# A change to a kernel

A Trainium2 kernel in raw Bass. Each change is traced through the code before it is run; then its result is given, and at the end why.

## The inputs

From the reference program:

~~~python
D_MODEL = 1024
BATCH = 1
SEQ = 256
DEPTH = 2
N_MIXERS = 2
N_RWKV_LAYERS = (DEPTH + 1) // 2
N_DSA_LAYERS = DEPTH // 2
N_META = 16
D_FF = 2816
NORM_EPS = 1e-6
HEAD_DIM = 64
ROPE_DIM = HEAD_DIM // 4
ROPE_THETA = 500000.0
RWKV_HEADS = D_MODEL // HEAD_DIM
D_DECAY_LORA = 64
D_AAA_LORA = 64
D_GATE_LORA = 160
RWKV_LN_EPS = 64e-5
ATT_HEADS = D_MODEL // HEAD_DIM
ATT_KV_HEADS = 4
ATT_GROUP = ATT_HEADS // ATT_KV_HEADS
IDX_HEADS = 8
IDX_DIM = 64
TOPK_MAX = 256
Q_BLOCK = 128
ATT_Q_W = ATT_HEADS * HEAD_DIM
ATT_KV_W = ATT_KV_HEADS * HEAD_DIM
IDX_Q_W = IDX_HEADS * IDX_DIM
ATT_SPLITS = (ATT_Q_W, ATT_Q_W + ATT_KV_W, ATT_Q_W + 2 * ATT_KV_W,
              ATT_Q_W + 2 * ATT_KV_W + IDX_Q_W, ATT_Q_W + 2 * ATT_KV_W + IDX_Q_W + IDX_DIM)
ATT_IN_W = ATT_Q_W + 2 * ATT_KV_W + IDX_Q_W + IDX_DIM + IDX_HEADS
DEPTH_2 = 1
HEAD_DIM_A = 64
N_HEADS_A = 8
WIDTH_A = N_HEADS_A * HEAD_DIM_A
DILATED_BRANCHES = ((128, 1), (512, 4), (2048, 16))
N_HEADS_B = 8
def setup_inputs(seed=0):
    out = dict(first_inputs(seed))
    for name, value in second_inputs(seed + 1).items():
        if name != "x":
            out[name + "_2"] = value
    return out
def setup_inputs(seed=0):
    import zlib
    import numpy as np
    out = dict(_drawn_inputs(seed))
    spreads = {}
    factors = {'rk_w1': 3.436,
     'rk_w2': 3.603,
     'rk_k_k': 3.227,
     'rk_lnx_g': 2.735,
     'at_q_g': 8.0,
     'at_k_g': 8.0,
     'norm_mix_g_2': 3.861,
     'qnorm_a_g_2': 8.0,
     'knorm_a_g_2': 7.873,
     'cq_norm_g_2': 8.0,
     'ckv_norm_g_2': 7.044,
     'qnorm_b_g_2': 8.0,
     'knorm_b_g_2': 8.0,
     'norm_ffn_g_2': 4.856}
    for name, (base, spread) in spreads.items():
        noise = np.random.default_rng([zlib.crc32(name.encode()), seed]).standard_normal(out[name].shape)
        drawn = base * np.exp(spread * noise) if base else spread * noise
        out[name] = __import__('jax').numpy.asarray(drawn.astype(out[name].dtype))
    for name, factor in factors.items():
        out[name] = (out[name] * factor).astype(out[name].dtype)
    return out
~~~

## The kernel

This version passes the check below. Parts that the changes do not touch are left out, as marked.

~~~python
import math
from contextlib import ExitStack, contextmanager
import numpy as np
import concourse.bass as bass
from concourse import mybir
F32 = mybir.dt.float32
F32R = mybir.dt.float32r
I32 = mybir.dt.int32
ALU = mybir.AluOpType
ACT = mybir.ActivationFunctionType
AX = mybir.AxisListType
D = 1024
KC = D // 128
# ... lines 14 to 24 left out
BLK = 96
CH = 32
NCH = 9
NB = 3
TP = NB * BLK
# ... lines 30 to 46 left out
U0, G0, UN, GN, UW = {}, {}, {}, {}, {}
_u = _g = 0
for _name, _n, _m, _w in STAGES:
    U0[_name], G0[_name], UN[_name], GN[_name], UW[_name] = _u, _g, _n, _m, _w
# ... lines 51 to 53 left out
RAW = 4
# ... lines 55 to 70 left out
def shape_constants():
# ... lines 72 to 74 left out
    half = np.arange(128) // 64
# ... lines 76 to 135 left out
class Link:
    def __init__(self, eng, sem):
        self.eng, self.sem, self.n, self.i, self.per = eng, sem, 0, None, 0
    def value(self):
        return self.n if self.i is None else self.i * self.per + self.n
    def do(self, ins):
        ins.then_inc(self.sem, 1)
        self.n += 1
    def sync(self):
        self.eng.wait_ge(self.sem, self.value())
    def __call__(self, ins):
        self.do(ins)
        self.sync()
    @contextmanager
    def loop(self, times, per):
        first = self.n
        with self.eng.Fori(0, times) as i:
            self.i, self.per = i, per
            yield i
            assert self.n - first == per, f"steps {self.n - first}, not {per}"
        self.i = None
        self.n = first + per * times
# ... lines 158 to 184 left out
def build(nc, t):
    ctx = ExitStack()
    with ctx:
        used = [0]
        class Region:
            def __init__(self, start):
                self.here = start
            def __call__(self, name, shape, dtype=F32):
                size = 4 * int(np.prod(shape[1:]))
                x = nc.alloc_sbuf_tensor_at(name, shape, dtype, offset=self.here)
                self.here += (size + 31) // 32 * 32
                used[0] = max(used[0], self.here)
                return x
# ... lines 198 to 203 stand in the diff
        h = keep("h", [128, KC, T])
        ident = keep("ident", [128, 128])
        ones = keep("ones", [128, 128])
        bo64 = keep("bo64", [128, 128])
        vec = keep("vec", [128, NVEC])
        ss = keep("ss", [128, T])
        rstd = keep("rstd", [128, T])
# ... lines 211 to 234 left out
        outt = ff("outt", [128, KC, SEQ])
        rk = Region(after_x1)
        hn = rk("hn", [128, KC, T])
        xx = rk("xx", [128, KC, T])
# ... lines 239 to 244 stand in the diff
        gh = rk("gh", [80, 2, T])
        gh_h = rk("gh_h", [80, 2, T], F32R)
        gh_l = rk("gh_l", [80, 2, T], F32R)
        wend = rk("wend", [128, KC, NCH])
        first = rk("first", [128, KC, NCH])
        R_ = rk("R_", [128, KC, TP])
        K_ = rk("K_", [128, KC, TP])
        V_ = rk("V_", [128, KC, TP])
        A_ = rk("A_", [128, KC, TP])
        B_ = rk("B_", [128, KC, TP])
        w_at = rk.here
        W_ = rk("W_", [128, KC, TP])
        masks = rk("masks", [128, 10, BLK])
# ... lines 258 to 260 left out
        r2 = Region(after_x1)
        wst = r2("wst", [128, KC, TP])
        Wc = r2("Wc", [128, KC, TP])
        ktmp = Region(after_x0)("ktmp", [128, KC, TP])
        kden = Region(arena)("kden", [128, KC, T])
        sc = Region(arena)
        U_ = sc("U_", [96, NB, 512])
# ... lines 268 to 289 stand in the diff
        vt = ds_("vt", [96, NB, 256])
        rot_a = ds_("rot_a", [128, 128])
        cs_a = ds_("cs_a", [128, 2, T])
        cap = ds_("cap", [128, 2, T])
# ... lines 294 to 297 left out
        m8 = ds_("m8", [128, 8])
# ... lines 299 to 338 left out
        PS = ctx.enter_context(nc.psum_tensor("PS", [128, 8, 512], F32))
        s_raw = [sem(f"raw_arrived{i}") for i in range(RAW)]
        s_hi = sem("hi_split")
        s_lo = sem("lo_split")
# ... lines 343 to 357 left out
        s_dve, s_act, s_pool = sem("dve_step"), sem("act_step"), sem("pool_step")
        s_h0 = sem("h_arrived")
        s_const = sem("constants_arrived")
        s_rkc = sem("scan_masks_arrived")
# ... lines 362 to 366 left out
        s_part = sem("part_of_unit")
        s_wa, s_dec = sem("decay_and_a_drained"), sem("decay_ready")
        s_kk, s_kksq, s_kkm, s_kkr = sem("kk_made"), sem("kk_squared"), sem("kk_summed"), sem("kk_root")
        s_rkr, s_bonm, s_bon = sem("bonus_products"), sem("bonus_summed"), sem("bonus_made")
# ... lines 371 to 377 stand in the diff
        s_sam, s_sau, s_dsm, s_s = sem("sa_product"), sem("sa_made"), sem("state_product"), sem("state_made")
        s_ysm, s_yse, s_ym, s_yc = sem("ys_product"), sem("ys_added"), sem("intra_product"), sem("y_added")
        s_mum, s_yc2, s_ysq, s_vm = sem("y_mean"), sem("y_centred"), sem("y_squared"), sem("y_var_sum")
        s_bv, s_bvr = sem("y_var"), sem("y_root")
# ... lines 382 to 397 left out
        after = {"f0": None, "f1": "f2", "f2": None, "f3": None}
        gain = {"f0": norm_col(0, 0), "f1": norm_col(0, 2), "f2": norm_col(1, 0), "f3": norm_col(1, 2)}
        def hv(n, a, b=None):
            b = a + 1 if b is None else b
# ... lines 402 to 407 stand in the diff
            link = Link(sp, None)
            r_arrived, r_split = sp.alloc_register("arrived"), sp.alloc_register("split")
            sp.dma_start(h[:, :, :], t["h0"]).then_inc(s_h0, 16)
            for dst, name in ((ident, "ident"), (ones, "ones"), (bo64, "bo64"), (vec, "vec")):
                sp.dma_start(dst[:, :], t[name]).then_inc(s_const, 16)
            def load(name):
                src, w, u0 = t["w_" + name], UW[name], U0[name]
                def body(us, i):
                    for u in us:
                        U = u0 + u
                        arrived, split = val(16 * (U // RAW), i, 16), val(2 * (U - RAW + 1), i, 8)
                        s = src[u] if i is None else src[bass.ds(i * 4 + u, 1)].rearrange("o p w -> (o p) w")
                        if i is not None:
# ... lines 421 to 426 stand in the diff
                        sp.dma_start(raw[U % RAW][:, 0:w], s).then_inc(s_raw[U % RAW], 16)
                turns(link, UN[name], 4, 0, body, RAW - u0 if u0 < RAW else 0)
            for name, *_ in STAGES:
                load(name)
            sp.wait_ge(s_free, G0["b_ff2"] + 8)
            sp.dma_start(t["out"], outt[:, :, :]).then_inc(s_out, 16)
            sp.wait_ge(s_out, 16)
# ... lines 434 to 439 stand in the diff
                    for u in us:
                        U = u0 + u
                        for q, part in enumerate(halves(w)):
                            pool.wait_ge(s_hi, val(2 * U + q + 1, i, 8))
                            if U >= SPL:
                                pool.wait_ge(s_unit, val(2 * (U - SPL) + q + 1, i, 8))
                            nc.gpsimd.tensor_tensor(wlo[U % SPL][:, part], raw[U % RAW][:, part],
# ... lines 447 to 452 stand in the diff
            for hd in range(16):
                e, g = hd % 2, hd // 4
                for b in range(2):
                    nk = META + 128 * (b + 1)
                    rows = slice(64 * e, 64 * e + 64)
                    vb = [(vt[0:min(BLK, nk - BLK * j), j, g * 64:g * 64 + 64], BLK * j, min(BLK, nk - BLK * j))
                          for j in range(-(-nk // BLK))]
# ... lines 460 to 509 left out
        def _(pe):
            link = Link(pe, None)
            mm = nc.tensor.matmul
# ... lines 513 to 520 left out
            def norm_sum(name, n):
                pe.wait_ge(s_ssa, 8 * (N0[name] + 1))
                mm(PS[:, 6, 0:n], ones[:, :], ss[:, 0:n], start=True, stop=True).then_inc(s_nmm, 1)
            def project(name, n, b, x, norm=None, straight=0):
                def body(us, i):
                    for u in us:
                        U, G = U0[name] + u, G0[name] + u
                        for mi in range(2):
                            pe.wait_ge(s_lo, val(2 * U + mi + 1, i, 8))
# ... lines 530 to 546 left out
            def project_down(name, n, hh, hl, stride, nk, ready):
                half = nk // 2
# ... lines 549 to 596 left out
            def attention(which):
                jobs, j0 = JOBS[which]
                for j in range(len(jobs) + 3):
                    if j < len(jobs):
# ... lines 601 to 603 left out
                        mm(PS[:, j % 2, 0:x["nk"]], x["q"], x["k"], start=True, stop=True).then_inc(s_lgm, 1)
# ... lines 605 to 630 left out
            pe.wait_ge(s_lo, 2 * U + 2)
# ... lines 632 to 639 left out
            pe.wait_ge(s_lo, 2 * U + 2)
# ... lines 641 to 649 left out
            pe.wait_ge(s_lo, 2 * U + 2)
# ... lines 651 to 660 left out
            for c in range(KC):
                if c >= 2:
                    pe.wait_ge(s_kkr, c - 1)
                mm(PS[:, 4 + c % 2, 0:T], bo64[:, :], ktmp[:, c, 0:T], start=True, stop=True).then_inc(s_kkm, 1)
            for c in range(KC):
                pe.wait_ge(s_rkr, c + 1)
# ... lines 667 to 741 stand in the diff
                    if ch:
                        pe.wait_ge(s_s, 8 * half + ch)
                        for p, e in heads:
                            last = mm(PS[r, 3 + e, p * 64:p * 64 + 64],
                                      A_[64 * e:64 * e + 64, 4 * half + p, ch * CH:ch * CH + CH],
                                      S_[ch % 2][64 * e:64 * e + 64, p * 64:p * 64 + 64], start=True, stop=True)
                        last.then_inc(s_sam, 1)
                    if ch < NCH - 1:
                        if ch:
                            pe.wait_ge(s_sau, 8 * half + ch)
# ... lines 752 to 756 left out
                    if ch:
                        if ch > 2:
                            pe.wait_ge(s_yse, 8 * half + ch - 2)
# ... lines 760 to 765 left out
                pe.wait_ge(s_sau, 8 * half + 8)
                for p in range(4):
                    if p >= 2:
                        pe.wait_ge(s_yc, 4 * half + p - 1)
# ... lines 770 to 775 left out
            for c in range(KC):
                if c == 0:
                    pe.wait_ge(s_yc, KC)
                if c >= 2:
                    pe.wait_ge(s_yc2, c - 1)
                mm(PS[:, 4 + c % 2, 0:T], bo64[:, :], K_[:, c, 0:T], start=True, stop=True).then_inc(s_mum, 1)
            for c in range(KC):
# ... lines 783 to 785 left out
                mm(PS[:, 6 + c % 2, 0:T], bo64[:, :], A_[:, c, 0:T], start=True, stop=True).then_inc(s_vm, 1)
            U = U0["g2"]
            pe.wait_ge(s_lo, 2 * U + 2)
# ... lines 789 to 807 left out
            pe.wait_ge(s_lo, 2 * U + 2)
# ... lines 809 to 916 left out
        def _(dve):
# ... lines 918 to 1055 left out
                        step(v.tensor_tensor_reduce(lg[:, c % 2, 0:nk], PS[:, j % 2, 0:nk], x["add"], x["scale"],
                                                    NEG * 100, ALU.add, ALU.max, amx[:, c:c + 1]))
# ... lines 1058 to 1073 left out
            def drain2(name, u, dst, rows=slice(0, 128), n=T):
                U, G = U0[name] + u, G0[name] + u
                dve.wait_ge(s_unit, 2 * (U + 1))
                v.tensor_copy(dst, PS[rows, bank(G):bank(G) + 2, 0:n]).then_inc(s_free, 1)
# ... lines 1078 to 1093 left out
            dve.wait_ge(s_ssa, 8 * N0["rk"] + 8)
# ... lines 1095 to 1101 left out
            def mix(s, which):
# ... lines 1103 to 1107 left out
                if s >= 2:
                    dve.wait_ge(s_unit, 2 * U0[("rk_k", "rk_v", "lora_wa", "lora_g")[s - 2]])
# ... lines 1110 to 1118 left out
            for u in range(4):
                drain2("rk_k", u, K_[:, 2 * u:2 * u + 2, 0:T])
            mix(3, 1)
            for u in range(4):
                drain2("rk_v", u, V_[:, 2 * u:2 * u + 2, 0:T])
# ... lines 1124 to 1137 left out
            for m in range(KC):
# ... lines 1139 to 1141 left out
                else:
                    dve.wait_ge(s_unit, 2 * (U0["wa2"] + 1))
                v.tensor_scalar(W_[:, m, 0:T], PS[:, bank(G), 0:T], col(VEC["w0"] + m), None, ALU.add).then_inc(s_wa, 1)
                v.tensor_scalar(a_g[:, m, :], PS[:, bank(G) + 1, 0:T], col(VEC["a0"] + m), None, ALU.add).then_inc(s_free, 1)
            for c in range(KC):
                v.tensor_scalar(A_[:, c, 0:T], K_[:, c, 0:T], col(VEC["k_k"] + c), None, ALU.mult).then_inc(s_kk, 1)
# ... lines 1148 to 1167 left out
            step(v.scalar_tensor_tensor(A_[:, :, 1:TP], A_[:, :, 1:TP], -1.0, Wc[:, :, 0:TP - 1], ALU.mult, ALU.mult))
            step(v.tensor_copy(A_[:, :, 0:TP:CH], first[:, :, :]))
            step(v.tensor_tensor(R_[:, :, :], R_[:, :, :], Wc[:, :, :], ALU.mult))
            step(v.reciprocal(Wc[:, :, :], Wc[:, :, :]))
            step(v.tensor_tensor(B_[:, :, :], B_[:, :, :], Wc[:, :, :], ALU.mult))
            step(v.tensor_tensor(K_[:, :, :], K_[:, :, :], Wc[:, :, :], ALU.mult))
            for c in range(KC):
                dve.wait_ge(s_bonm, c + 1)
# ... lines 1176 to 1230 stand in the diff
                dve.wait_ge(s_yv, 4 * half + 4)
                for ch in range(NCH):
                    b, r = ch // 3, slice(CH * (ch % 3), CH * (ch % 3) + CH)
                    if ch:
                        dve.wait_ge(s_sam, 8 * half + ch)
                        us = U_[r, b, :].rearrange("s (p e i) -> s e p i", e=2, i=64)
                        v.tensor_tensor(us, us, PS[r, 3:5, 0:256].rearrange("s e (p i) -> s e p i", i=64),
                                        ALU.add).then_inc(s_sau, 1)
                    if ch < NCH - 1:
# ... lines 1240 to 1247 left out
                        dve.wait_ge(s_dsm, 8 * half + ch + 1)
                        v.tensor_tensor(new[:, :], add, PS[:, 5, 0:256], ALU.add).then_inc(s_s, 1)
                        dve.wait_ge(s_s, 8 * half + ch + 1)
                    if ch:
                        dve.wait_ge(s_ysm, 8 * half + ch)
# ... lines 1253 to 1255 left out
                dve.wait_ge(s_yse, 8 * half + 8)
                for p in range(4):
                    dve.wait_ge(s_ym, 4 * half + p + 1)
                    c = 4 * half + p
                    v.tensor_tensor(K_[:, c, :], K_[:, c, :], PS[:, p % 2, 0:TP], ALU.add).then_inc(s_yc, 1)
            dve.wait_ge(s_yc, KC)
# ... lines 1262 to 1265 left out
            for c in range(KC):
                dve.wait_ge(s_vm, c + 1)
                v.tensor_scalar(B_[:, c, 0:T], PS[:, 6 + c % 2, 0:T], 1 / HD, LN_EPS, ALU.mult, ALU.add).then_inc(s_bv, 1)
# ... lines 1269 to 1278 left out
            for g in range(4):
# ... lines 1280 to 1282 left out
                else:
                    dve.wait_ge(s_unit, 2 * (U0["g2"] + 1))
                v.tensor_tensor(V_[:, 2 * g:2 * g + 2, 0:T], PS[:, bank(G):bank(G) + 2, 0:T],
                                R_[:, 2 * g:2 * g + 2, 0:T], ALU.mult).then_inc(s_free, 1)
            dve.wait_ge(s_free, G0["g2"] + 4)
# ... lines 1288 to 1298 left out
            for name, c0 in (("at_q", 0), ("at_k", 8), ("at_qi", 12), ("at_tail", 16)):
                for u in range(UN[name]):
                    drain2(name, u, rawq[:, c0 + 2 * u:c0 + 2 * u + 2, :])
# ... lines 1302 to 1304 left out
            v.tensor_copy(vt[0:T - 2 * BLK, 2, :], PS[0:T - 2 * BLK, bank(G) + 1, 0:256]).then_inc(s_free, 1)
# ... lines 1306 to 1312 left out
            for b in range(2):
                nk = META + 128 * (b + 1)
                for hd in range(8):
                    n = b * 8 + hd
                    dve.wait_ge(s_rl, n + 1)
                    if hd == 0:
                        ins = v.tensor_scalar(score[:, b, 0:nk], rel[:, n % 2, 0:nk], wit[:, b, 0:1], None, ALU.mult)
                    else:
                        ins = v.scalar_tensor_tensor(score[:, b, 0:nk], rel[:, n % 2, 0:nk], wit[:, b, hd:hd + 1],
                                                     score[:, b, 0:nk], ALU.mult, ALU.add)
                    ins.then_inc(s_ra, 1)
                    dve.wait_ge(s_ra, n + 1)
            for b in range(2):
                nk = META + 128 * (b + 1)
                step(v.tensor_tensor(taken[0][:, b, 0:nk], score[:, b, 0:nk], cap[:, b, 0:nk], ALU.min))
                for rnd in range(TOPK // 8):
                    src, dst = taken[rnd % 2][:, b, 0:nk], taken[(rnd + 1) % 2][:, b, 0:nk]
# ... lines 1330 to 1373 left out
            for k in range(8):
                dve.wait_ge(s_csq, k + 1)
                n = 0 if k < 6 else 1
                if k in (0, 6):
                    ins = v.tensor_copy(bt[:, n, :], csq[:, k, :])
                else:
                    ins = v.tensor_tensor(bt[:, n, :], bt[:, n, :], csq[:, k, :], ALU.add)
# ... lines 1381 to 1437 left out
        def _(act):
# ... lines 1439 to 1441 left out
            def f(out, in_, func, **kw):
                return a.activation(out, in_, func, **kw)
# ... lines 1444 to 1479 left out
            def residual(name, n, w, units, norm, split):
                def body(js, i):
                    for j in js:
# ... lines 1483 to 1494 left out
                        for q in range(w if split else 0):
# ... lines 1496 to 1498 left out
                            f(xh[0][:, o, 0:n].rearrange("p o n -> p (o n)"), xg[:, j % 2, q, 0:n], ACT.Copy).then_inc(s_xh, 1)
                turns(step, 8 // w, 4, 0, body)
            def split_input(name, b, made, n, chunks=range(KC)):
                for k in chunks:
                    act.wait_ge(s_xm, XM0[name] + k + 1)
                    f(xh[b][:, k, 0:n], made(k), ACT.Copy).then_inc(s_xh, 1)
            def head_norms(which):
                tiles = [x for x in TILES[which] if x["norm"]]
                c0 = NT0[which]
# ... lines 1508 to 1519 left out
            def attention(which):
                jobs, j0 = JOBS[which]
                for j in range(len(jobs) + 4):
# ... lines 1523 to 1530 left out
                    if 0 <= j - 2 < len(jobs):
# ... lines 1532 to 1536 left out
                        if which == "at":
                            short = x["v"][-1][2]
                            f(pts[0:BLK, c % 2, 0:nv - 1, :], PS[0:BLK, 2 + c % 2, 0:(nv - 1) * 128].rearrange(
                                "p (n q) -> p n q", q=128), ACT.Copy).then_inc(s_act, 1)
                            step.n += 1
                            f(pts[0:short, c % 2, nv - 1, :], PS[0:short, 2 + c % 2, (nv - 1) * 128:nv * 128],
                              ACT.Copy).then_inc(s_pte, 1)
                        else:
                            f(pts[:, c % 2, 0:nv, :], PS[:, 2 + c % 2, 0:nv * 128].rearrange("p (n q) -> p n q", q=128),
                              ACT.Copy).then_inc(s_pte, 1)
                    if 0 <= j - 3 < len(jobs):
# ... lines 1548 to 1550 left out
                        f(xh[1][r, x["head"] // 2, 128 * x["b"]:128 * x["b"] + 128], PS[r, 4 + c % 2, 0:128],
                          ACT.Copy).then_inc(s_oh, 1)
            act.dma_start(masks[:, :, :], t["scan"].rearrange("p (k s) -> p k s", s=BLK)).then_inc(s_rkc, 16)
            hi(0)
            act.wait_ge(s_h0, 16)
            for m in range(KC):
# ... lines 1557 to 1560 left out
                f(xh[0][:, m, :], xg[:, (m // 2) % 2, m % 2, :], ACT.Copy).then_inc(s_xh, 1)
# ... lines 1562 to 1564 left out
            def mixed(s):
                if s >= 2:
                    act.wait_ge(s_unit, 2 * U0[("rk_k", "rk_v", "lora_wa", "lora_g")[s - 2]])
# ... lines 1568 to 1580 left out
            f(lh_h[:, :], lh[:, :], ACT.Copy).then_inc(s_lhh, 1)
# ... lines 1582 to 1585 left out
            f(gh_h[:, :, :], gh[:, :, :], ACT.Copy).then_inc(s_ghh, 1)
# ... lines 1587 to 1589 left out
            act.wait_ge(s_free, G0["wa2"] + KC)
            step(f(a_g[:, :, :], a_g[:, :, :], ACT.Sigmoid))
            f(W_[:, :, 0:T], W_[:, :, 0:T], ACT.Exp, scale=-math.exp(-0.5)).then_inc(s_dec, 1)
            act.wait_ge(s_kk, KC)
            f(ktmp[:, :, 0:T], A_[:, :, 0:T], ACT.Square).then_inc(s_kksq, 1)
# ... lines 1595 to 1617 stand in the diff
                f(A_[:, c, 0:T], R_[:, c, 0:T], ACT.Square).then_inc(s_ysq, 1)
            act.wait_ge(s_bv, KC)
            f(B_[:, :, 0:T], B_[:, :, 0:T], ACT.Sqrt).then_inc(s_bvr, 1)
            hi(U0["g2"] + 1)
            for k in range(KC):
                act.wait_ge(s_free, G0["g2"] + k // 2 + 1)
                f(xh[1][:, k, :], V_[:, k, 0:T], ACT.Copy).then_inc(s_xh, 1)
# ... lines 1625 to 1629 left out
            for dst, name in ((rot_a[:, :], "rot_a"), (cs_a[:, :, :], "cs_a"), (cap[:, :, :], "cap")):
                src = t[name] if name == "rot_a" else t[name].rearrange("p (c n) -> p c n", c=2)
                act.dma_start(dst, src).then_inc(s_dsc, 16)
# ... lines 1633 to 1648 left out
            for dst, name in ((causal, "causal"), (rot_b, "rot_b"), (freq, "freq"), (distt, "dist")):
                act.dma_start(dst[:, :], t[name]).then_inc(s_bc, 16)
            act.dma_start(relb[:, :, :], t["relb"]).then_inc(s_bc, 16)
            act.dma_start(posi[:, :], t["pos"].broadcast_to([128, SEQ])).then_inc(s_bc, 16)
# ... lines 1653 to 1708 left out
def layout(inp):
# ... lines 1710 to 1723 left out
    g2 = np.zeros((1, 128, 2, D), np.float32)
# ... lines 1725 to 1771 left out
~~~

## The check

Each version is built for the chip and then run in the instruction-level simulator with its race detector on. The run must end, and the outputs must be finite and agree with the reference within bounds. A version can fail by a data race, a semaphore race, a deadlock, NaN or inf, wrong values, a read of memory that it has not written, or a refusal by the build. The simulator fills memory that was never written with NaN and refuses most reads of bytes that still belong to an earlier tile. The race detector takes semaphore waits and drains, with what follows from them, as order. Queue order serves between TensorE's matmuls and transposes, except in the row-tile case below; on another engine it does not order a compute instruction's write after an earlier compute instruction's read, whatever the distance. It also counts as data races, when nothing orders them, two engines on one PSUM bank and 32-partition quadrant, reads included; two matmuls from different row tiles of one tiling mode into one bank and quadrant; and two Pool instructions in which different Q7 cores both read or both write the same 16 partitions, the cores being counted from each operand's start partition. A wait on an engine's compute instruction covers its earlier compute instructions. Most reads of SBUF or PSUM bytes last written under another tensor's name are refused, padding included.

## Change 1, to the kernel above

~~~diff
--- before.py
+++ after.py
@@ -198,6 +198,7 @@
         def sem(name):
             return ctx.enter_context(nc.semaphore(name))
         keep = Region((nc.sbuf_base + 63) // 32 * 32)
+        keep_at = keep.here
         raw = [keep(f"raw{i}", [128, 2048]) for i in range(RAW)]
         whi = [keep(f"whi{i}", [128, 2048], F32R) for i in range(SPL)]
         wlo = [keep(f"wlo{i}", [128, 2048], F32R) for i in range(SPL)]
@@ -239,6 +240,7 @@
         rk.here = after_x1 + 2 * 4 * KC * TP
         a_g = rk("a_g", [128, KC, T])
         head_end = rk.here
+        lh_at = rk.here
         lh = rk("lh", [128, T])
         lh_h = rk("lh_h", [128, T], F32R)
         lh_l = rk("lh_l", [128, T], F32R)
@@ -268,22 +270,28 @@
         mrb = sc("mrb", [96, 8, TP])
         btok = sc("btok", [96, NB, 512])
         GV = sc("GV", [128, NCH, 256])
-        L_ = [sc(f"L{e}", [96, TP]) for e in range(2)]
-        LT = [sc(f"LT{e}", [96, TP]) for e in range(2)]
-        LM = [sc(f"LM{e}", [96, TP]) for e in range(2)]
-        XX = [sc(f"XX{e}", [96, TP]) for e in range(2)]
-        XT = [sc(f"XT{e}", [96, TP]) for e in range(2)]
-        QQ = [sc(f"QQ{e}", [96, TP]) for e in range(2)]
+        L_ = QQ = [sc(f"L{e}", [96, TP]) for e in range(4)]
+        LT = [sc(f"LT{e}", [96, TP]) for e in range(4)]
+        xx_at = sc.here
+        XX = [sc(f"XX{e}", [96, TP]) for e in range(4)]
+        lm_at = sc.here
+        LM = [sc(f"LM{e}", [96, TP]) for e in range(4)]
+        XT = [sc(f"XT{e}", [96, TP]) for e in range(4)]
         lak = [sc(f"lak{e}", [96, TP]) for e in range(2)]
-        mrk = [sc(f"mrk{e}", [96, TP]) for e in range(2)]
-        atok = sc("atok", [96, NB, 128])
-        ktok = sc("ktok", [96, NB, 128])
-        vtok = sc("vtok", [96, NB, 128])
-        p1 = sc("p1", [96, NB, 128])
-        bh = sc("bh", [128, TP])
-        kh = sc("kh", [128, TP])
-        S_ = [sc(f"S{e}", [128, 256]) for e in range(2)]
-        St = sc("St", [128, 256])
+        in_raw = Region(keep_at + (U0["rk_o"] + 3) % RAW * 8192)
+        mrk_at = in_raw.here
+        mrk = [in_raw(f"mrk{e}", [96, TP]) for e in range(4)]
+        lak += [in_raw(f"lak{e}", [96, TP]) for e in range(2, 4)]
+        atok = [sc(f"atok{e}", [96, NB, 128]) for e in range(2)]
+        ktok = [sc("ktok0", [96, NB, 128]), Region(rk.here)("ktok1", [96, NB, 128])]
+        in_lh = Region(lh_at)
+        vtok = [in_lh(f"vtok{e}", [96, NB, 128]) for e in range(2)]
+        in_lm, in_mrk, in_xx = Region(lm_at), Region(mrk_at), Region(xx_at)
+        p1 = [in_lm(f"p1{e}", [96, NB, 128]) for e in range(2)]
+        bh = [in_mrk(f"bh{e}", [128, TP]) for e in range(2)]
+        kh = [in_mrk(f"kh{e}", [128, TP]) for e in range(2)]
+        S_ = [in_xx(f"S{e}", [128, 256]) for e in range(2)]
+        St = in_xx("St", [128, 256])
         assert sc.here <= head_end, (sc.here, head_end)
         ds_ = Region(after_x1)
         rawq = ds_("rawq", [128, 18, T])
@@ -371,7 +379,8 @@
         s_bk, s_tr = sem("pair_ready"), sem("transposed")
         s_tka, s_tkd = sem("tokens_major_act"), sem("tokens_major_dve")
         s_gm, s_gr = sem("gram_product"), sem("gram_masked")
-        s_lm, s_q, s_qc, s_xt = sem("level_ready"), sem("level_q"), sem("level_q_copied"), sem("level_update")
+        s_lm, s_q, s_qc, s_xt = sem("level_mask"), sem("level_q"), sem("level_q_copied"), sem("level_update")
+        s_xd = sem("level_added")
         s_p1, s_p1c, s_um, s_ue = sem("lak_v"), sem("lak_v_copied"), sem("u_product"), sem("u_copied")
         s_ztm, s_zt, s_yvm, s_yv = sem("z_product"), sem("z_copied"), sem("yv_product"), sem("yv_copied")
         s_gvm, s_gv = sem("gamma_product"), sem("gamma_copied")
@@ -402,6 +411,10 @@
             return h[:, a:b, T - n:T]
         def bank(G):
             return 2 * (G % 2)
+        def mask(k):
+            return masks[0:BLK, k, :].unsqueeze(1).broadcast_to([BLK, NB, BLK])
+        def blocks(x):
+            return x.rearrange("p (b t) -> p b t", b=NB)
         block = ctx.enter_context(nc.Block())
         @block.sync
         def _(sp):
@@ -421,6 +434,8 @@
                             sp.reg_mov(r_arrived, arrived)
                             sp.reg_mov(r_split, split)
                             arrived, split = r_arrived, r_split
+                        if name == "rk_o" and u == 3:
+                            sp.wait_ge(s_yc, KC)
                         if U >= RAW:
                             sp.wait_ge(s_raw[U % RAW], arrived)
                             sp.wait_ge(s_lo, split)
@@ -434,6 +449,34 @@
         @block.gpsimd
         def _(pool):
             link = Link(pool, None)
+            def scan_part():
+                step = Link(pool, s_pool)
+                tt = nc.gpsimd.tensor_tensor
+                pool.wait_ge(s_lo, 2 * (U0["g2"] + 1))
+                pool.wait_ge(s_rkc, 16)
+                pool.wait_ge(s_bon, KC)
+                for q in range(4):
+                    for pp in range(2):
+                        if q and pp == 0:
+                            pool.wait_ge(s_yvm, 2 * q)
+                        for n, (dst, src) in enumerate(((bh[pp], B_), (kh[pp], K_))):
+                            ins = tt(dst[:, :].rearrange("p (n t) -> p n t", t=CH),
+                                     src[:, 2 * q + pp, :].rearrange("p (n t) -> p n t", t=CH),
+                                     wend[:, 2 * q + pp, :].unsqueeze(2).broadcast_to([128, NCH, CH]), ALU.mult)
+                            ins.then_inc(s_bk, 1)
+                    for e in range(4):
+                        pool.wait_ge(s_gr, 20 * q + 5 * e + 2)
+                        step.do(tt(blocks(XX[e][:, :]), blocks(L_[e][:, :]), mask(3), ALU.mult))
+                        step.do(tt(blocks(XT[e][:, :]), blocks(LT[e][:, :]), mask(4), ALU.mult))
+                        step.sync()
+                        tt(blocks(XX[e][:, :]), blocks(XX[e][:, :]), mask(9), ALU.add).then_inc(s_pool, 1)
+                        tt(blocks(XT[e][:, :]), blocks(XT[e][:, :]), mask(9), ALU.add).then_inc(s_pool, 1)
+                        step.n += 2
+                        tt(blocks(LM[e][:, :]), blocks(LT[e][:, :]), mask(5), ALU.mult).then_inc(s_lm, 1)
+                    for lv in range(1, 4):
+                        for e in range(4):
+                            pool.wait_ge(s_q, 16 * q + 4 * (lv - 1) + e + 1)
+                            tt(blocks(LM[e][:, :]), blocks(LT[e][:, :]), mask(5 + lv), ALU.mult).then_inc(s_lm, 1)
             for name, n, _m, w in STAGES:
                 u0 = U0[name]
                 def body(us, i):
@@ -447,6 +490,8 @@
                                                     whi[U % SPL][:, part].bitcast(F32), ALU.subtract
                                                     ).then_inc(s_lo, 1)
                 turns(link, n, 4, 0, body)
+                if name == "g2":
+                    scan_part()
         HB = {f"f{i}": FC * i for i in range(4)}
         def dsa_jobs():
             out = []
@@ -667,75 +712,89 @@
                 if c >= 2:
                     pe.wait_ge(s_bon, c - 1)
                 mm(PS[:, 4 + c % 2, 0:T], bo64[:, :], ktmp[:, c, 0:T], start=True, stop=True).then_inc(s_bonm, 1)
+            def bl(b):
+                return slice(b * BLK, b * BLK + BLK)
+            def tk(e):
+                return slice(64 * e, 64 * e + 64)
+            def per_block(out, left, right):
+                for e in range(2):
+                    for b in range(NB):
+                        last = mm(out(e, b), left(e, b), right(e, b), start=True, stop=True)
+                return last
             for half in range(2):
-                for p in range(4):
-                    c = 4 * half + p
-                    pe.wait_ge(s_bk, c + 1)
-                    for n, src in enumerate((A_[:, c, :], bh[:, :], kh[:, :], V_[:, c, :])):
-                        for b in range(NB):
-                            last = nc.tensor.transpose(PS[0:BLK, n, b * 128:b * 128 + 128],
-                                                       src[:, b * BLK:b * BLK + BLK], ident[:, :])
-                        last.then_inc(s_tr, 1)
-                    for n in range(10):
-                        e, ty = n // 5, n % 5
-                        r = slice(64 * e, 64 * e + 64)
-                        if n == 4:
-                            pe.wait_ge(s_tka, 2 * c + 2)
-                            pe.wait_ge(s_tkd, 2 * c + 2)
+                for q in (2 * half, 2 * half + 1):
+                    c0 = 2 * q
+                    if q:
+                        for s in (s_zt, s_gv, s_yv, s_ue):
+                            pe.wait_ge(s, c0)
+                        if q == 2:
+                            pe.wait_ge(s_yc, 4)
+                    for pp in range(2):
+                        c = c0 + pp
+                        pe.wait_ge(s_bk, 2 * c + 2)
+                        for n, src in enumerate((A_[:, c, :], bh[pp][:, :], kh[pp][:, :], V_[:, c, :])):
+                            for b in range(NB):
+                                last = nc.tensor.transpose(PS[0:BLK, 4 * pp + n, b * 128:b * 128 + 128],
+                                                           src[:, bl(b)], ident[:, :])
+                            last.then_inc(s_tr, 1)
+                    for n in range(20):
+                        c, e, ty = c0 + n // 10, n // 5 % 2, n % 5
+                        if n in (0, 4):
+                            pe.wait_ge(s_tka, 2 * (c0 + n // 4) + 2)
+                            pe.wait_ge(s_tkd, 2 * (c0 + n // 4) + 2)
                         if n >= 8:
-                            pe.wait_ge(s_gr, 10 * c + n - 7)
+                            pe.wait_ge(s_gr, 20 * q + n - 7)
                         left = (B_, A_, K_, B_, K_)[ty]
                         right = (A_, B_, A_, R_, R_)[ty]
                         for b in range(NB):
-                            bl = slice(b * BLK, b * BLK + BLK)
-                            last = mm(PS[0:BLK, (4 + n) % 8, bl], left[r, c, bl], right[r, c, bl],
+                            last = mm(PS[0:BLK, n % 8, bl(b)], left[tk(e), c, bl(b)], right[tk(e), c, bl(b)],
                                       start=True, stop=True)
                         last.then_inc(s_gm, 1)
+                    pe.wait_ge(s_gr, 20 * q + 20)
                     for lv in range(4):
-                        for e in range(2):
-                            pe.wait_ge(s_lm, (c * 5 + lv) * 2 + e + 1)
+                        for e in range(4):
+                            pe.wait_ge(s_lm, 16 * q + 4 * lv + e + 1)
+                            if lv:
+                                pe.wait_ge(s_xd, 16 * q + 4 * (lv - 1) + e + 1)
                             for b in range(NB):
-                                bl = slice(b * BLK, b * BLK + BLK)
-                                last = mm(PS[0:BLK, e, bl], LM[e][:, bl], XX[e][:, bl], start=True, stop=True)
+                                last = mm(PS[0:BLK, e, bl(b)], LM[e][:, bl(b)], XX[e][:, bl(b)], start=True, stop=True)
                             last.then_inc(s_q, 1)
-                        for e in range(2):
-                            pe.wait_ge(s_qc, (c * 4 + lv) * 2 + e + 1)
+                        for e in range(4):
+                            pe.wait_ge(s_qc, 16 * q + 4 * lv + e + 1)
+                            if lv < 3:
+                                for b in range(NB):
+                                    mm(PS[0:BLK, 4 + e, bl(b)], XT[e][:, bl(b)], QQ[e][:, bl(b)], start=True, stop=True)
                             for b in range(NB):
-                                bl = slice(b * BLK, b * BLK + BLK)
-                                if lv < 3:
-                                    mm(PS[0:BLK, 2 + e, bl], XT[e][:, bl], QQ[e][:, bl], start=True, stop=True)
-                            for b in range(NB):
-                                bl = slice(b * BLK, b * BLK + BLK)
-                                last = mm(PS[0:BLK, 4 + e, bl], QQ[e][:, bl], XT[e][:, bl], start=True, stop=True)
+                                last = mm(PS[0:BLK, e, bl(b)], QQ[e][:, bl(b)], XT[e][:, bl(b)], start=True, stop=True)
                             last.then_inc(s_xt, 1)
-                    pe.wait_ge(s_lm, (c * 5 + 4) * 2 + 2)
-                    def per_block(out, left, right):
-                        for e in range(2):
-                            for b in range(NB):
-                                last = mm(out(e, b), left(e, b), right(e, b), start=True, stop=True)
-                        return last
-                    def bl(b):
-                        return slice(b * BLK, b * BLK + BLK)
-                    def tk(e):
-                        return slice(64 * e, 64 * e + 64)
-                    per_block(lambda e, b: PS[0:BLK, 6, b * 128 + 64 * e:b * 128 + 64 * e + 64],
-                              lambda e, b: lak[e][:, bl(b)], lambda e, b: vtok[:, b, tk(e)]).then_inc(s_p1, 1)
-                    per_block(lambda e, b: PS[tk(e), 0, bl(b)],
-                              lambda e, b: atok[:, b, tk(e)], lambda e, b: XT[e][:, bl(b)]).then_inc(s_ztm, 1)
-                    per_block(lambda e, b: PS[tk(e), 1, bl(b)],
-                              lambda e, b: vtok[:, b, tk(e)], lambda e, b: mrk[e][:, bl(b)]).then_inc(s_yvm, 1)
-                    for ch in range(NCH):
-                        b, r = ch // 3, slice(CH * (ch % 3), CH * (ch % 3) + CH)
-                        for e in range(2):
-                            last = mm(PS[tk(e), 2 + ch % 3, b * 64:b * 64 + 64], ktok[r, b, tk(e)], vtok[r, b, tk(e)],
-                                      start=True, stop=True)
-                    last.then_inc(s_gvm, 1)
-                    pe.wait_ge(s_p1c, c + 1)
-                    per_block(lambda e, b: PS[0:BLK, 7, b * 128 + 64 * e:b * 128 + 64 * e + 64],
-                              lambda e, b: XT[e][:, bl(b)], lambda e, b: p1[:, b, tk(e)]).then_inc(s_um, 1)
+                    pe.wait_ge(s_xd, 16 * q + 16)
+                    for pp in range(2):
+                        per_block(lambda e, b: PS[0:BLK, pp, b * 128 + 64 * e:b * 128 + 64 * e + 64],
+                                  lambda e, b: lak[2 * pp + e][:, bl(b)], lambda e, b: vtok[pp][:, b, tk(e)]).then_inc(s_p1, 1)
+                    for pp in range(2):
+                        per_block(lambda e, b: PS[tk(e), 2 + pp, bl(b)],
+                                  lambda e, b: atok[pp][:, b, tk(e)], lambda e, b: XT[2 * pp + e][:, bl(b)]).then_inc(s_ztm, 1)
+                    for pp in range(2):
+                        per_block(lambda e, b: PS[tk(e), 4 + pp, bl(b)],
+                                  lambda e, b: vtok[pp][:, b, tk(e)], lambda e, b: mrk[2 * pp + e][:, bl(b)]).then_inc(s_yvm, 1)
+                    for pp in range(2):
+                        pe.wait_ge(s_p1c, c0 + pp + 1)
+                        per_block(lambda e, b: PS[0:BLK, 6 + pp, b * 128 + 64 * e:b * 128 + 64 * e + 64],
+                                  lambda e, b: XT[2 * pp + e][:, bl(b)], lambda e, b: p1[pp][:, b, tk(e)]).then_inc(s_um, 1)
+                    for pp in range(2):
+                        pe.wait_ge(s_zt, c0 + pp + 1)
+                        if pp:
+                            pe.wait_ge(s_yv, c0 + 2)
+                        for ch in range(NCH):
+                            b, r = ch // 3, slice(CH * (ch % 3), CH * (ch % 3) + CH)
+                            for e in range(2):
+                                last = mm(PS[tk(e), 3 * pp + ch % 3, b * 64:b * 64 + 64], ktok[pp][r, b, tk(e)],
+                                          vtok[pp][r, b, tk(e)], start=True, stop=True)
+                        last.then_inc(s_gvm, 1)
                 heads = [(p, e) for p in range(4) for e in range(2)]
                 pe.wait_ge(s_ue, 4 * half + 4)
                 pe.wait_ge(s_zt, 4 * half + 4)
+                pe.wait_ge(s_gv, 4 * half + 4)
                 for ch in range(NCH):
                     b, r0 = ch // 3, CH * (ch % 3)
                     r = slice(r0, r0 + CH)
@@ -1176,55 +1235,35 @@
                 v.tensor_tensor(bonus[:, c, :], PS[:, 4 + c % 2, 0:T], V_[:, c, 0:T], ALU.mult).then_inc(s_bon, 1)
             dve.wait_ge(s_bon, KC)
             dve.wait_ge(s_rkc, 16)
-            def mask(k):
-                return masks[0:BLK, k, :].unsqueeze(1).broadcast_to([BLK, NB, BLK])
-            def blocks(x):
-                return x.rearrange("p (b t) -> p b t", b=NB)
+            dve.wait_ge(s_lo, 2 * (U0["g2"] + 1))
             for half in range(2):
-                for p in range(4):
-                    c = 4 * half + p
-                    if c:
-                        dve.wait_ge(s_zt, c)
-                        dve.wait_ge(s_gv, c)
-                        dve.wait_ge(s_yv, c)
-                        dve.wait_ge(s_ue, c)
-                    for n, (dst, src) in enumerate(((bh, B_), (kh, K_))):
-                        ins = v.tensor_tensor(dst[:, :].rearrange("p (n t) -> p n t", t=CH),
-                                              src[:, c, :].rearrange("p (n t) -> p n t", t=CH),
-                                              wend[:, c, :].unsqueeze(2).broadcast_to([128, NCH, CH]), ALU.mult)
-                        if n:
-                            ins.then_inc(s_bk, 1)
-                        else:
-                            step(ins)
-                    for n, dst in enumerate((ktok, vtok)):
-                        dve.wait_ge(s_tr, 4 * c + 3 + n)
-                        v.tensor_copy(dst[:, :, :], PS[0:BLK, 2 + n, 0:384].rearrange("p (b f) -> p b f", b=NB)).then_inc(s_tkd, 1)
-                    for n in range(10):
+                for q in (2 * half, 2 * half + 1):
+                    c0 = 2 * q
+                    for pp in range(2):
+                        for n, dst in enumerate((ktok[pp], vtok[pp])):
+                            dve.wait_ge(s_tr, 4 * (c0 + pp) + 3 + n)
+                            v.tensor_copy(dst[:, :, :], PS[0:BLK, 4 * pp + 2 + n, 0:384].rearrange("p (b f) -> p b f", b=NB)
+                                          ).then_inc(s_tkd, 1)
+                    for n in range(20):
                         e, ty = n // 5, n % 5
-                        dst = (LT[e][:, :], L_[e][:, :], lak[e][:, :], mrb[:, 2 * p + e, :], mrk[e][:, :])[ty]
-                        dve.wait_ge(s_gm, 10 * c + n + 1)
-                        v.tensor_tensor(blocks(dst), blocks(PS[0:BLK, (4 + n) % 8, 0:TP]), mask((0, 1, 0, 2, 2)[ty]),
+                        dst = (LT[e][:, :], L_[e][:, :], lak[e][:, :], mrb[:, 4 * (q % 2) + e, :], mrk[e][:, :])[ty]
+                        dve.wait_ge(s_gm, 20 * q + n + 1)
+                        v.tensor_tensor(blocks(dst), blocks(PS[0:BLK, n % 8, 0:TP]), mask((0, 1, 0, 2, 2)[ty]),
                                         ALU.mult).then_inc(s_gr, 1)
-                    dve.wait_ge(s_gr, 10 * c + 10)
-                    for e in range(2):
-                        for dst, src, mk in ((XX, L_, 3), (XT, LT, 4)):
-                            step(v.tensor_tensor(blocks(dst[e][:, :]), blocks(src[e][:, :]), mask(mk), ALU.mult))
-                            step(v.tensor_tensor(blocks(dst[e][:, :]), blocks(dst[e][:, :]), mask(9), ALU.add))
-                        v.tensor_tensor(blocks(LM[e][:, :]), blocks(LT[e][:, :]), mask(5), ALU.mult).then_inc(s_lm, 1)
                     for lv in range(4):
-                        for e in range(2):
-                            dve.wait_ge(s_xt, (c * 4 + lv) * 2 + e + 1)
+                        for e in range(4):
+                            dve.wait_ge(s_xt, 16 * q + 4 * lv + e + 1)
                             if lv < 3:
-                                step(v.tensor_tensor(XX[e][:, :], XX[e][:, :], PS[0:BLK, 2 + e, 0:TP], ALU.add))
-                                step(v.tensor_tensor(XT[e][:, :], XT[e][:, :], PS[0:BLK, 4 + e, 0:TP], ALU.add))
-                                v.tensor_tensor(blocks(LM[e][:, :]), blocks(LT[e][:, :]), mask(6 + lv), ALU.mult).then_inc(s_lm, 1)
-                            else:
-                                v.tensor_tensor(XT[e][:, :], XT[e][:, :], PS[0:BLK, 4 + e, 0:TP], ALU.add).then_inc(s_lm, 1)
-                    dve.wait_ge(s_yvm, c + 1)
-                    v.tensor_copy(K_[:, c, :], PS[:, 1, 0:TP]).then_inc(s_yv, 1)
-                    dve.wait_ge(s_um, c + 1)
-                    v.tensor_copy(U_[:, :, p * 128:p * 128 + 128],
-                                  PS[0:BLK, 7, 0:384].rearrange("p (b f) -> p b f", b=NB)).then_inc(s_ue, 1)
+                                step.do(v.tensor_tensor(XX[e][:, :], XX[e][:, :], PS[0:BLK, 4 + e, 0:TP], ALU.add))
+                            v.tensor_tensor(XT[e][:, :], XT[e][:, :], PS[0:BLK, e, 0:TP], ALU.add).then_inc(s_xd, 1)
+                    for pp in range(2):
+                        dve.wait_ge(s_yvm, c0 + pp + 1)
+                        v.tensor_copy(K_[:, c0 + pp, :], PS[:, 4 + pp, 0:TP]).then_inc(s_yv, 1)
+                    for pp in range(2):
+                        dve.wait_ge(s_um, c0 + pp + 1)
+                        p = 2 * (q % 2) + pp
+                        v.tensor_copy(U_[:, :, p * 128:p * 128 + 128],
+                                      PS[0:BLK, 6 + pp, 0:384].rearrange("p (b f) -> p b f", b=NB)).then_inc(s_ue, 1)
                 q4 = slice(4 * half, 4 * half + 4)
                 dve.wait_ge(s_gv, 4 * half + 4)
                 dve.wait_ge(s_ue, 4 * half + 4)
@@ -1595,23 +1634,28 @@
             for c in range(KC):
                 act.wait_ge(s_kkm, c + 1)
                 f(kden[:, c, :], PS[:, 4 + c % 2, 0:T], ACT.Sqrt).then_inc(s_kkr, 1)
-            for half in range(2):
-                for p in range(4):
-                    c = 4 * half + p
-                    for n, dst in enumerate((atok[:, :, :], btok[:, :, p * 128:p * 128 + 128])):
-                        act.wait_ge(s_tr, 4 * c + n + 1)
-                        f(dst, PS[0:BLK, n, 0:384].rearrange("p (b f) -> p b f", b=NB), ACT.Copy).then_inc(s_tka, 1)
-                    for lv in range(4):
-                        for e in range(2):
-                            act.wait_ge(s_q, (c * 4 + lv) * 2 + e + 1)
-                            f(QQ[e][:, :], PS[0:BLK, e, 0:TP], ACT.Copy).then_inc(s_qc, 1)
-                    act.wait_ge(s_p1, c + 1)
-                    f(p1[:, :, :], PS[0:BLK, 6, 0:384].rearrange("p (b f) -> p b f", b=NB), ACT.Copy).then_inc(s_p1c, 1)
-                    act.wait_ge(s_ztm, c + 1)
-                    f(A_[:, c, :], PS[:, 0, 0:TP], ACT.Copy).then_inc(s_zt, 1)
-                    act.wait_ge(s_gvm, c + 1)
+            for q in range(4):
+                c0 = 2 * q
+                for pp in range(2):
+                    p = 2 * (q % 2) + pp
+                    for n, dst in enumerate((atok[pp][:, :, :], btok[:, :, p * 128:p * 128 + 128])):
+                        act.wait_ge(s_tr, 4 * (c0 + pp) + n + 1)
+                        f(dst, PS[0:BLK, 4 * pp + n, 0:384].rearrange("p (b f) -> p b f", b=NB), ACT.Copy).then_inc(s_tka, 1)
+                for lv in range(4):
+                    for e in range(4):
+                        act.wait_ge(s_q, 16 * q + 4 * lv + e + 1)
+                        f(QQ[e][:, :], PS[0:BLK, e, 0:TP], ACT.Copy).then_inc(s_qc, 1)
+                for pp in range(2):
+                    act.wait_ge(s_p1, c0 + pp + 1)
+                    f(p1[pp][:, :, :], PS[0:BLK, pp, 0:384].rearrange("p (b f) -> p b f", b=NB), ACT.Copy).then_inc(s_p1c, 1)
+                for pp in range(2):
+                    act.wait_ge(s_ztm, c0 + pp + 1)
+                    f(A_[:, c0 + pp, :], PS[:, 2 + pp, 0:TP], ACT.Copy).then_inc(s_zt, 1)
+                for pp in range(2):
+                    p = 2 * (q % 2) + pp
+                    act.wait_ge(s_gvm, c0 + pp + 1)
                     f(GV[:, :, p * 64:p * 64 + 64].rearrange("q (b j) i -> q j b i", j=3),
-                      PS[:, 2:5, 0:192].rearrange("q j (b i) -> q j b i", i=64),
+                      PS[:, 3 * pp:3 * pp + 3, 0:192].rearrange("q j (b i) -> q j b i", i=64),
                       ACT.Copy).then_inc(s_gv, 1)
             for c in range(KC):
                 act.wait_ge(s_yc2, c + 1)
~~~

### Trace

1. Hunks in order.
- `keep_at` marks the raw area and `lh_at` marks `lh`.
- The scan buffers become four-head sets. `QQ` aliases `L_`. `mrk` and `lak[2:4]` lie in a raw slot, with `bh`/`kh` over `mrk`. `vtok` lies over `lh*`, `p1` over `LM`, `S_`/`St` over `XX`, and `ktok1` at `rk.here`.
- `s_xd` is new. `mask` and `blocks` move up.
- SP gains a `s_yc` wait at `rk_o` unit 3.
- Pool gains `scan_part` (bk, XX/XT start, LM).
- The PE, DVE and ACT loops run over q = 0..3 with two pairs each. PSUM banks are renumbered.

2. Space in `sc`. Old: 16 tiles of 1152 B (18432), four of 1536 (6144), bh+kh 2304, three of 1024 (3072), in all 29952. New: L, LT, XX, LM, XT at 4 each is 20·1152 = 23040, lak 2304, atok 3072, ktok0 1536, in all 29952. Equal, so the assert holds. Overlays: mrk 4608 + lak 2304 = 6912 of 8192. bh+kh = 4608, exactly mrk. vtok 3072 of lh's 3·1088 = 3264. p1 3072 and S_+St 3072 each fit in 4608. `ktok1` adds 1536 B after the last rk tile. What sits at lines 258 to 260, and the overall limit, are not printed.

3. Is the raw slot free? `(U0["rk_o"]+3) % 4` equals `(U0["rk_o"]-1) % 4`. `hi(U0["g2"] + 1)` after the scan suggests that g2 is the one unit before rk_o, so this is g2's slot. Pool waits `s_lo, 2*(U0["g2"]+1)`, which covers its own read of raw and, through `s_hi`, ACT's. DVE waits the same value. The next DMA into the slot is rk_o unit 3, which now waits `s_yc, KC`, reached only after both halves. Units 0..2 use the other slots.

4. Can Pool's move deadlock? `s_lo` of g2 needs ACT's split of g2. No `hi` stands inside the printed scan part of ACT, and the next one is g2+1, so the g2 split precedes the scan. rk_o's low parts now follow the scan on Pool, but their `s_hi` also comes after the scan. No cycle here.

5. Pool, pair products. It waits `s_bon, KC`, a DVE count after the last steps on B_ and K_. Each pp adds 2 to `s_bk`. PE waits 2c+2: c=0 gives 2, c=3 gives 8, c=7 gives 16, matching. For q=1 Pool waits `s_yvm` 2, both products of q=0, so mrk's readers are done before bh overwrites it. DVE's mrk write precedes through `s_gr, 20*q+20`. Conversely, DVE writes mrk[0] at gram n=4, after `s_gm`, and PE issued all transposes before that. DVE overwrites K_[c] after `s_yvm`, behind `s_bk`, so Pool's read of K_[c] is finished.

6. Pool, start of levels. `s_gr` 20q+5e+2 is the L product of head e (n=5e+1): e=0 gives 2, e=3 gives 17, q=3 e=3 gives 77. XX and XT are each written, then `step.sync()` precedes the in-place adds. The Trainium skill's GPSIMD page warns that consecutive Pool instructions do not synchronise the cores. Here the wait stands, and all operands start at partition 0. The two adds are independent, `step.n += 2` counts them, and LM's `s_lm` completion covers them. GPSIMD touches only SBUF.

7. Levels. `s_lm` order is four at level 0, then four per lv: 16q+4lv+e+1. Pool rewrites LM[e] after `s_q` 16q+4(lv-1)+e+1, PE's read of it. Masks 5, 6, 7, 8 match the old ones. Could PE read an XX that DVE has not updated? `s_xd` 16q+4(lv-1)+e+1 sits on XT's add, after XX's add on the same engine, and a wait covers earlier ones. Is QQ over L_ a hazard? ACT writes QQ[e] after `s_q`, which follows `s_lm`, which follows Pool's read of L_. Both names are the same tensor.

8. Level banks. The q product goes to bank e, QQ drains it (`s_qc`), then XT·QQ goes to 4+e and QQ·XT to e. DVE drains both before `s_xd`. The next level's q product in bank e waits for that. Level 0 waits `s_gr` 20q+20, so all gram banks are empty. DVE's own rereads of XX and XT are ordered through s_xd, PE and s_xt.

9. Transposes and grams. Pair 0 fills banks 0-3, pair 1 banks 4-7. n=0 waits tka and tkd 2c0+2 and n=4 waits 2c0+4, so banks 0-3 and then 4-7 are drained. n≥8 waits `s_gr` 20q+n-7, e.g. n=8 waits gram 0 in bank 0, and n=19 waits gram 11 in bank 3. Row tiles differ between heads, but a bank is reused only after its drain. DVE `e = n//5` gives 0..3, and mrb index 4(q%2)+e gives 0..7.

10. Tail products. p1 uses banks 0,1, zt 2,3, yv 4,5, um 6,7. PE holds `s_xd` 16q+16 first. Gamma pp=0 writes 0,1,2: banks 0,1 were drained under `s_p1c` c0+2 and bank 2 under `s_zt` c0+1. pp=1 writes 3,4,5 after `s_zt` c0+2 and `s_yv` c0+2. Each gamma bank takes one `ch % 3`, hence one row strip, so no two row tiles share a bank. ACT reads 3pp..3pp+2, matching.

11. Order of progress. ACT runs p1, zt, GV. DVE runs yv, then ue. PE runs p1, zt, yv, um, then gamma, each wait fed by something already issued. No loop of waits.

12. Next q and the scan. q≥1 transposes wait zt, gv, yv, ue at c0, and q=2 adds `s_yc` 4. The scan now waits `s_gv` as well, needed since gamma covers banks 3-5. S_ over XX: DVE writes it after `s_ue` 4half+4, behind every PE read of XX. Pool's XX write at q=2 needs `s_gr` 42, after DVE's scan and, through `s_gm`, PE's. p1 over LM: ACT writes after `s_p1`, and Pool's next LM write needs `s_gr` of the next q, behind `s_um`. Every overlay is fully rewritten under its own name before being read.

13. First use of old bytes: kden, ktmp, a_g and Wc end before `s_bon` reaches KC. vtok over lh is written after `s_tr`, when the wa2 products are long drained. gh lies beyond lh's 3264 B and stays intact for g2.

14. Weighing. No printed line yields a race, cycle or miscount. The riskiest new access is Pool writing `bh`/`kh` over `mrk` in g2's raw slot, closed by `pool.wait_ge(s_yvm, 2 * q)`, the `s_lo` wait and SP's `s_yc` wait. What remains is unseen: the neighbours of `ktok1`, the stage order and the total space. The forecast is a pass.

Verdict before the run: it passes the check (chance of passing: 85 in 100).

### Result

The version passed the check.

## Why change 1 passed

A near version read memory that it had not written, or went out of bounds:

~~~text
RuntimeError: Attempt to read data for sbuf tensor gh_l_90 (id: 47) accessed memory that's potentially conflicting with
  - m8_163 (line 194, 
~~~

From that version to this one:

~~~diff
--- before.py
+++ after.py
@@ -381,5 +381,5 @@
         s_gm, s_gr = sem("gram_product"), sem("gram_masked")
         s_lm, s_q, s_qc, s_xt = sem("level_mask"), sem("level_q"), sem("level_q_copied"), sem("level_update")
-        s_scan, s_xd = sem("scan_inputs"), sem("level_added")
+        s_xd = sem("level_added")
         s_p1, s_p1c, s_um, s_ue = sem("lak_v"), sem("lak_v_copied"), sem("u_product"), sem("u_copied")
         s_ztm, s_zt, s_yvm, s_yv = sem("z_product"), sem("z_copied"), sem("yv_product"), sem("yv_copied")
@@ -455,5 +455,5 @@
                 pool.wait_ge(s_lo, 2 * (U0["g2"] + 1))
                 pool.wait_ge(s_rkc, 16)
-                pool.wait_ge(s_scan, 1)
+                pool.wait_ge(s_bon, KC)
                 for q in range(4):
                     for pp in range(2):
@@ -1235,5 +1235,4 @@
                 v.tensor_tensor(bonus[:, c, :], PS[:, 4 + c % 2, 0:T], V_[:, c, 0:T], ALU.mult).then_inc(s_bon, 1)
             dve.wait_ge(s_bon, KC)
-            v.memset(m8[:, :], 0.0).then_inc(s_scan, 1)
             dve.wait_ge(s_rkc, 16)
             dve.wait_ge(s_lo, 2 * (U0["g2"] + 1))
~~~

Pool now forms `bh` and `kh` from `B_` and `K_`, so it needs a signal that DVE has finished scaling them. `pool.wait_ge(s_bon, KC)` supplies it: the bonus products that raise `s_bon` follow the scaling steps on DVE, and a wait on an engine's compute instruction covers its earlier compute instructions. No extra write is needed.

The near version took that signal from an added `v.memset(m8[:, :], 0.0).then_inc(s_scan, 1)`. `m8` is allocated in `ds_`, which starts at `after_x1` and reuses the `rk` area. The message says its bytes conflict with `gh_l`, the low part of the gate input. `gh_l` is a tensor of the first layer, and the message shows that it is still read after the memset, likely by the `g2` products after the scan. The dummy write therefore put zeros into live data under a later phase's name. Dropping the memset and waiting on `s_bon` keeps the order and leaves `gh_l` alone.

The deciding rule is the check's: most reads of SBUF or PSUM bytes last written under another tensor's name are refused. The overlap comes from the message.

The other overlays hold. `vtok` takes 3072 of the 3264 B of the `lh` tensors and stops before `gh`. `bh`/`kh` over `mrk` wait for `s_yvm`.

The trace in hindsight. The forecast was right. Step 5 decided it by naming `pool.wait_ge(s_bon, KC)` as the handoff of `B_` and `K_`, and step 13 by noting that gh "stays intact for g2", which is the very data the near version damaged. The recounts hold: 29952 B before and after, 6912 of 8192, `s_gr` 77 for q=3, e=3. Steps 2, 3, 4 and 13 rested partly on left-out lines: the neighbours of `ktok1`, the stage order, the splits on ACT and the last readers of old buffers. The pass settles those for the simulator; a run on a chip was not run.

To carry over. When work moves to another engine and needs a handoff, check whether an existing instruction's increment already covers it. If a dummy write is added as a signal, check that its destination does not overlay a tensor that is still to be read.
